# A change to a kernel

A Trainium2 kernel in Tile for eight cores. Each change is traced through the code before it is run; then its result is given, and at the end why.

## The inputs

From the reference program:

~~~python
D_MODEL = 2048
BATCH = 1
SEQ = 256
DEPTH = 1
HEAD_DIM = 128
MOBA_HEADS = D_MODEL // (2 * HEAD_DIM)
MOBA_BLOCK = 256
MOBA_TOPK = 3
MOBA_Q_CHUNK = 64
DIFF_HEADS = D_MODEL // (4 * HEAD_DIM)
DIFF_V_DIM = 2 * HEAD_DIM
DIFF_Q_BLOCK = 128
ROT_DIM = HEAD_DIM // 4
ROPE_THETA = 500000.0
D_FF = 4 * D_MODEL
PLE_DIM = 256
NORM_EPS = 1e-6
MOBA_WIDTH = MOBA_HEADS * HEAD_DIM
DIFF_QK_WIDTH = DIFF_HEADS * 2 * HEAD_DIM
DIFF_V_WIDTH = DIFF_HEADS * DIFF_V_DIM
IN_WIDTH = 3 * MOBA_WIDTH + 2 * DIFF_QK_WIDTH + DIFF_V_WIDTH + 2 * D_MODEL
kernel_name = "hybrid_moba_diffattn_gated_block"
F32 = jnp.float32
_drawn_inputs = setup_float32
def setup_float32(seed: int = 0) -> dict:
    key = jax.random.key(0)
    ks = jax.random.split(key, 24)
    n = lambda k_, shape, s: jax.random.normal(k_, shape, F32) * s
    gain = lambda k_, dim: 1.0 + 0.02 * jax.random.normal(k_, (DEPTH, dim), F32)
    return {
        "x": n(ks[0], (BATCH, SEQ, D_MODEL), 1.0),
        "p": n(ks[1], (DEPTH, BATCH, SEQ, PLE_DIM), 1.0),
        "w_in": n(ks[2], (DEPTH, D_MODEL, IN_WIDTH), D_MODEL ** -0.5),
        "w_br_moba": n(ks[3], (DEPTH, MOBA_WIDTH, D_MODEL), MOBA_WIDTH ** -0.5),
        "w_br_diff": n(ks[4], (DEPTH, DIFF_V_WIDTH, D_MODEL), DIFF_V_WIDTH ** -0.5),
        "w_out": n(ks[5], (DEPTH, D_MODEL, D_MODEL), D_MODEL ** -0.5),
        "lambda_q1": n(ks[6], (DEPTH, HEAD_DIM), 0.1),
        "lambda_k1": n(ks[7], (DEPTH, HEAD_DIM), 0.1),
        "lambda_q2": n(ks[8], (DEPTH, HEAD_DIM), 0.1),
        "lambda_k2": n(ks[9], (DEPTH, HEAD_DIM), 0.1),
        "diff_subln_g": gain(ks[10], DIFF_V_DIM),
        "g_mix_pre": gain(ks[11], D_MODEL),
        "g_mix_post": gain(ks[12], D_MODEL),
        "w_up": n(ks[13], (DEPTH, D_MODEL, D_FF), D_MODEL ** -0.5),
        "w_down": n(ks[14], (DEPTH, D_FF, D_MODEL), D_FF ** -0.5),
        "g_mlp_pre": gain(ks[15], D_MODEL),
        "g_mlp_post": gain(ks[16], D_MODEL),
        "w_ple_proj": n(ks[17], (DEPTH, PLE_DIM, D_MODEL), PLE_DIM ** -0.5),
        "w_ple_gate": n(ks[18], (DEPTH, D_MODEL, D_MODEL), D_MODEL ** -0.5),
        "g_ple_pre": gain(ks[19], D_MODEL),
        "g_ple_post": gain(ks[20], D_MODEL),
    }
def setup_float32(seed=0):
    import zlib
    import numpy as np
    out = dict(_drawn_inputs(seed))
    spreads = {}
    factors = {'diff_subln_g': 4.232,
     'g_mix_post': 4.345,
     'g_mlp_pre': 13.602,
     'g_mlp_post': 19.779,
     'g_ple_pre': 34.001,
     'g_ple_post': 26.587}
    for name, (base, spread) in spreads.items():
        noise = np.random.default_rng([zlib.crc32(name.encode()), seed]).standard_normal(out[name].shape)
        drawn = base * np.exp(spread * noise) if base else spread * noise
        out[name] = __import__('jax').numpy.asarray(drawn.astype(out[name].dtype))
    for name, factor in factors.items():
        out[name] = (out[name] * factor).astype(out[name].dtype)
    return out
def setup_inputs():
    return {k: jnp.asarray(v).astype(jnp.bfloat16) for k, v in setup_float32(0).items()}
~~~

## The kernel

This version passes the check below.

~~~python
import numpy as np
import ml_dtypes
import concourse.bass as bass
from concourse import mybir
F32 = mybir.dt.float32
BF = mybir.dt.bfloat16
ALU = mybir.AluOpType
ACTF = mybir.ActivationFunctionType
AX = mybir.AxisListType
D = 2048
EPS = 1e-6
LAMBDA_INIT = 0.8 - 0.6
SCALE = 128 ** -0.5
CORES = ("core_a", "core_b", "hbm")
def input_shard_spec():
    return {
        "w_br_moba": (None, None, CORES),
        "w_br_diff": (None, None, CORES),
        "w_out": (None, None, CORES),
        "w_up": (None, None, CORES),
        "w_down": (None, CORES, None),
        "w_ple_proj": (None, None, CORES),
        "w_ple_gate": (None, None, CORES),
    }
def _consts():
    half = 16
    inv = 1.0 / (500000.0 ** (np.arange(half, dtype=np.float32) * 2.0 / 32))
    ang = np.arange(256, dtype=np.float32)[:, None] * inv[None, :]
    cs = np.stack([np.cos(ang), np.sin(ang)], axis=1).reshape(2, 128, 2, half)
    f = np.zeros((128, 64 + 128), np.float32)
    f[:, 0:64] = cs.transpose(1, 0, 2, 3).reshape(128, 64)
    p = np.arange(128)
    f[:, 64:192] = (p[:, None] // 8 == p[None, :] // 8).astype(np.float32) / D
    b = np.zeros((128, 256), np.float32)
    b[:, 0:128] = np.eye(128)
    b[:, 128:256] = np.where(p[None, :] <= p[:, None], 0.0, -1e30)
    m = np.zeros((8, 128, 4), np.float32)
    for r in range(8):
        d = 1.0 if r >= 4 else 0.0
        m[r, :] = [d, 1 - d, d * EPS + (1 - d), d / 256.0]
    return f, b.astype(ml_dtypes.bfloat16), m
def kernel(tc, ins, outs):
    nc = tc.nc
    cf, cb, cm = _consts()
    cf_d = nc.inline_tensor(cf, name="cst_f")
    cb_d = nc.inline_tensor(cb, name="cst_b")
    cm_d = nc.inline_tensor(cm, name="cst_m")
    x, out = ins["x"][0], outs[0][0]
    groups = [list(range(8))]
    with (
        tc.sbuf_pool(name="w", bufs=1) as wp,
        tc.sbuf_pool(name="s", bufs=1) as sp,
        tc.psum_pool(name="ps", bufs=5) as pmm,
        tc.psum_pool(name="pt", bufs=3) as ptp,
    ):
        def mm_tile(shape, dt=F32):
            return pmm.tile(shape, dt, tag="mm", name="mm")
        def tp_tile(shape, dt=F32):
            return ptp.tile(shape, dt, tag="tp", name="tp")
        def st(name, shape, dt=F32):
            return sp.tile(shape, dt, name=name)
        recv = {}
        for h in range(2):
            recv["o", h] = st(f"ro{h}", [128, 8, 2, 128], BF)
            recv["m", h] = st(f"rm{h}", [128, 8, 2, 128], BF)
            recv["mo", h] = st(f"rmo{h}", [128, 256], BF)
            recv["u2", h] = st(f"ru2{h}", [128, 8, 2, 8, 16], BF)
            recv["ff", h] = st(f"rff{h}", [128, 8, 256], BF)
            recv["u3", h] = st(f"ru3{h}", [128, 8, 16, 16], BF)
            recv["e", h] = st(f"re{h}", [128, 256], BF)
            recv["f", h] = st(f"rf{h}", [128, 8, 256], BF)
        keys = list(recv)
        pid = nc.sync.partition_id()
        xa = [wp.tile([128, D], BF, name=f"x{h}", tag=f"x{h}") for h in range(2)]
        for h in range(2):
            nc.sync.dma_start(out=xa[h][:], in_=x[h * 128:(h + 1) * 128, :])
        cbt = st("cbt", [128, 256], BF)
        nc.scalar.dma_start(out=cbt[:], in_=cb_d[:, :])
        ident, maskb = cbt[:, 0:128], cbt[:, 128:256]
        gl = st("gl", [22, 128], BF)
        nc.scalar.dma_start(out=gl[0:16, :], in_=ins["g_mix_pre"][0].rearrange("(k p) -> k p", p=128))
        nc.scalar.dma_start(out=gl[16:18, :], in_=ins["diff_subln_g"][0].rearrange("(k p) -> k p", p=128))
        for i, n in enumerate(["lambda_q1", "lambda_k1", "lambda_q2", "lambda_k2"]):
            nc.gpsimd.dma_start(out=gl[18 + i:19 + i, :], in_=ins[n][0:1, :])
        cft = st("cft", [128, 192])
        nc.scalar.dma_start(out=cft[:], in_=cf_d[:, :])
        bones = cft[:, 64:192]
        win = ins["w_in"][0].rearrange("(k p) f -> p k f", p=128)
        base = nc.sync.snap(pid * 256 + (pid // 4) * 2048, min_val=0, max_val=3072 + 768)
        wqkv = wp.tile([128, 16, 768], BF, name="wqkv", tag="wqkv")
        for kc in range(4):
            for s in range(3):
                nc.sync.dma_start(
                    out=wqkv[:, kc * 4:kc * 4 + 4, s * 256:(s + 1) * 256],
                    in_=win[:, kc * 4:kc * 4 + 4, bass.ds(base + s * 1024, 256)],
                )
        wg = wp.tile([128, 16, 512], BF, name="wg", tag="wg")
        for kc in range(2):
            for s in range(2):
                nc.sync.dma_start(
                    out=wg[:, kc * 8:kc * 8 + 8, s * 256:(s + 1) * 256],
                    in_=win[:, kc * 8:kc * 8 + 8, bass.ds(pid * 256 + (6144 + s * 2048), 256)],
                )
        cmt = st("cmt", [128, 4])
        nc.sync.dma_start(out=cmt[:], in_=cm_d[bass.ds(pid, 1), :, :].rearrange("a p f -> (a p) f"))
        m_, m1_, mb_, ms_ = (cmt[:, i:i + 1] for i in range(4))
        wbr = wp.tile([128, 2, 8, 256], BF, name="wbr", tag="wbr")
        for i, n in enumerate(["w_br_moba", "w_br_diff"]):
            nc.sync.dma_start(out=wbr[:, i], in_=ins[n][0].rearrange("(k p) f -> p k f", p=128))
        xs = []
        for h in range(2):
            t = st(f"xs{h}", [128, 256], BF)
            nc.sync.dma_start(out=t[:], in_=x[bass.ds(pid * 16 + h * 128, 16), :].rearrange("t (c f) -> (t c) f", c=8))
            xs.append(t)
        gt = {}
        for n in ["g_mix_post", "g_mlp_pre", "g_mlp_post", "g_ple_pre", "g_ple_post"]:
            gt[n] = st(n, [128, 256], BF)
            nc.scalar.dma_start(
                out=gt[n][:],
                in_=ins[n][0].rearrange("(c f) -> c f", c=8).partition_broadcast(16),
            )
        pt = st("pt", [128, 2, 256], BF)
        nc.scalar.dma_start(out=pt[:], in_=ins["p"][0, 0].rearrange("(h t) f -> t h f", h=2))
        wpp = wp.tile([128, 2, 256], BF, name="wpp")
        nc.scalar.dma_start(out=wpp[:], in_=ins["w_ple_proj"][0].rearrange("(k p) f -> p k f", p=128))
        with tc.collective(replica_groups=groups, shared_outs=[recv[k][:] for k in keys], sems=len(keys)) as cc:
            sem = dict(zip(keys, cc.sems))
            def send(key, src, **pattern):
                inc = cc.remote_dma_broadcast_einops(recv[key][:], src, remote_sem=sem[key], **pattern)
                cc.wait_inc(sem[key], inc, acquire=[recv[key][:]])
            glp = tp_tile([128, 22], BF)
            nc.tensor.transpose(glp[:], gl[:], ident[0:22, 0:22])
            glT = st("glT", [128, 22])
            nc.vector.tensor_copy(out=glT[:], in_=glp[:])
            ones = st("ones", [128, 128])
            nc.vector.memset(ones[:], 1.0)
            eps_t = st("eps_t", [128, 1])
            nc.vector.memset(eps_t[:], EPS)
            nc.scalar.preload_act_table_set("natural_log_exp_and_others")
            def rsqrt(dst, src, bias, scale):
                nc.scalar.activation(dst, src, ACTF.Ln, bias=bias, scale=scale)
                nc.scalar.activation(dst, dst, ACTF.Exp, scale=-0.5)
            xT = [wp.tile([128, 16, 128], BF, name=f"xT{h}") for h in range(2)]
            rstd0, rq, rh = [], [], []
            for h in range(2):
                for b in range(2):
                    tp = tp_tile([128, 8, 128], BF)
                    for k in range(8):
                        kk = b * 8 + k
                        nc.tensor.transpose(tp[:, k], xa[h][:, kk * 128:(kk + 1) * 128], ident)
                    nc.vector.tensor_tensor(
                        out=xT[h][:, b * 8:b * 8 + 8], in0=tp[:],
                        in1=glT[:, b * 8:b * 8 + 8].unsqueeze(2).broadcast_to([128, 8, 128]), op=ALU.mult)
                sq = wp.tile([128, D], BF, name="sqx", tag="wo")
                ss = st(f"ss0{h}", [128, 1])
                nc.scalar.activation(sq[:], xa[h][:], ACTF.Square, accum_out=ss[:])
                r = st(f"r0{h}", [128, 3])
                rsqrt(r[:, 0:1], ss[:], eps_t[:], 1.0 / D)
                nc.vector.tensor_scalar(r[:, 1:2], r[:, 0:1], SCALE, None, ALU.mult)
                nc.vector.tensor_scalar(r[:, 2:3], r[:, 0:1], 0.5, None, ALU.mult)
                rstd0.append(r[:, 0:1]); rq.append(r[:, 1:2]); rh.append(r[:, 2:3])
            wo = wp.tile([128, 16, 256], BF, name="wo", tag="wo")
            for kc in range(2):
                nc.sync.dma_start(out=wo[:, kc * 8:kc * 8 + 8], in_=ins["w_out"][0].rearrange("(k p) f -> p k f", p=128)[:, kc * 8:kc * 8 + 8])
            wup = wp.tile([128, 16, 1024], BF, name="wup")
            for kc in range(8):
                nc.sync.dma_start(out=wup[:, kc * 2:kc * 2 + 2], in_=ins["w_up"][0].rearrange("(k p) f -> p k f", p=128)[:, kc * 2:kc * 2 + 2])
            pr = st("pr", [128, 2])
            nc.vector.tensor_tensor(out=pr[:], in0=glT[:, 18:22:2], in1=glT[:, 19:22:2], op=ALU.mult)
            lp = tp_tile([128, 2])
            nc.tensor.matmul(lp[:], ones[:], pr[:], start=True, stop=True)
            le = st("le", [128, 2])
            nc.scalar.activation(le[:], lp[:], ACTF.Exp)
            lam = st("lam", [128, 1])
            nc.vector.scalar_tensor_tensor(lam[:], le[:, 0:1], LAMBDA_INIT, le[:, 1:2], ALU.add, ALU.subtract)
            mlam = st("mlam", [128, 1])
            nc.vector.tensor_tensor(out=mlam[:], in0=lam[:], in1=m_, op=ALU.mult)
            coef = st("coef", [128, 2, 2])
            nc.vector.memset(coef[:, 0, 0:1], 1.0)
            nc.vector.tensor_copy(out=coef[:, 0, 1:2], in_=m_)
            nc.vector.tensor_scalar(coef[:, 1, 0:1], mlam[:], -1.0, None, ALU.mult)
            nc.vector.tensor_tensor(out=coef[:, 1, 1:2], in0=m1_, in1=mlam[:], op=ALU.subtract)
            geff = st("geff", [128, 2])
            nc.vector.tensor_scalar(geff[:], glT[:, 16:18], 1.0 - LAMBDA_INIT, -1.0, ALU.mult, ALU.add)
            nc.vector.tensor_scalar(geff[:], geff[:], m_, 1.0, ALU.mult, ALU.add)
            onesm = st("onesm", [128, 128], BF)
            nc.vector.tensor_scalar(onesm[:], ones[:], ms_, None, ALU.mult)
            pq = [mm_tile([128, 512]) for h in range(2)]
            pv = [mm_tile([128, 256]) for h in range(2)]
            for k in range(16):
                for h in range(2):
                    nc.tensor.matmul(pq[h][:], xT[h][:, k], wqkv[:, k, 0:512], start=k == 0, stop=k == 15)
                    nc.tensor.matmul(pv[h][:], xT[h][:, k], wqkv[:, k, 512:768], start=k == 0, stop=k == 15)
            qkT, v = [], []
            for h in range(2):
                cs = cft[:, h * 32:h * 32 + 32].rearrange("p (s f) -> p s f", s=2)
                tab = st(f"tab{h}", [128, 2, 4, 16])
                for s in range(2):
                    nc.vector.tensor_scalar(tab[:, s, 0:2], cs[:, s:s + 1].broadcast_to([128, 2, 16]), rq[h], None, ALU.mult)
                    nc.vector.tensor_scalar(tab[:, s, 2:4], cs[:, s:s + 1].broadcast_to([128, 2, 16]), rstd0[h], None, ALU.mult)
                qk = sp.tile([128, 4, 128], BF, name="qk", tag="qk")
                nc.scalar.activation(qk[:, 0:2], pq[h][:, 0:256].rearrange("p (j d) -> p j d", j=2), ACTF.Copy, scale=rq[h])
                nc.scalar.activation(qk[:, 2:4], pq[h][:, 256:512].rearrange("p (j d) -> p j d", j=2), ACTF.Copy, scale=rstd0[h])
                x12 = pq[h][:].rearrange("p (j d) -> p j d", j=4)[:, :, 0:32].rearrange("p j (a f) -> p j a f", a=2)
                tc_ = st(f"tc{h}", [128, 4, 2, 16])
                ts_ = st(f"ts{h}", [128, 4, 2, 16])
                nc.vector.tensor_tensor(out=tc_[:], in0=x12, in1=tab[:, 0].unsqueeze(2).broadcast_to([128, 4, 2, 16]), op=ALU.mult)
                nc.vector.tensor_tensor(out=ts_[:], in0=x12, in1=tab[:, 1].unsqueeze(2).broadcast_to([128, 4, 2, 16]), op=ALU.mult)
                nc.vector.tensor_tensor(out=qk[:, :, 0:16], in0=tc_[:, :, 0], in1=ts_[:, :, 1], op=ALU.subtract)
                nc.vector.tensor_tensor(out=qk[:, :, 16:32], in0=tc_[:, :, 1], in1=ts_[:, :, 0], op=ALU.add)
                vt = st(f"v{h}", [128, 256], BF)
                nc.scalar.activation(vt[:], pv[h][:], ACTF.Copy, scale=rstd0[h])
                v.append(vt)
                tp = tp_tile([128, 4, 128], BF)
                for j in range(4):
                    nc.tensor.transpose(tp[:, j], qk[:, j], ident)
                qT = st(f"qkT{h}", [128, 4, 128], BF)
                nc.vector.tensor_copy(out=qT[:], in_=tp[:])
                qkT.append(qT)
            for h in range(2):
                nk = (h + 1) * 128
                sc = tp_tile([128, 2, 256])
                for j in range(2):
                    for kt in range(h + 1):
                        last = kt == h
                        nc.tensor.matmul(sc[:, j, kt * 128:(kt + 1) * 128], qkT[h][:, j], qkT[kt][:, 2 + j], start=True, stop=not last)
                        if last:
                            nc.tensor.matmul(sc[:, j, kt * 128:(kt + 1) * 128], ident, maskb, start=False, stop=True)
                nm = st(f"nm{h}", [128, 2])
                nc.vector.tensor_reduce(nm[:], sc[:, :, 0:nk], AX.X, ALU.max, negate=True)
                pr_ = st(f"pr{h}", [128, 2, 256], BF)
                l = st(f"l{h}", [128, 2])
                for j in range(2):
                    nc.scalar.activation(pr_[:, j, 0:nk], sc[:, j, 0:nk], ACTF.Exp, bias=nm[:, j:j + 1], accum_out=l[:, j:j + 1])
                rl = st(f"rl{h}", [128, 2])
                nc.vector.reciprocal(rl[:], l[:])
                wc = st(f"wc{h}", [128, 2, 2])
                nc.vector.tensor_tensor(out=wc[:], in0=coef[:], in1=rl[:].unsqueeze(2).broadcast_to([128, 2, 2]), op=ALU.mult)
                dg = sp.tile([128, 2, 2, 128], BF, name="dg", tag="dg")
                for i in range(2):
                    for j in range(2):
                        nc.vector.tensor_scalar(dg[:, i, j], ident, wc[:, i, j:j + 1], None, ALU.mult)
                at = st(f"at{h}", [128, 2, 2, 128], BF)
                for kt in range(h + 1):
                    ap_ = tp_tile([128, 2, 128])
                    for i in range(2):
                        nc.tensor.matmul(ap_[:].rearrange("p a b -> p (a b)"), pr_[:, i, kt * 128:(kt + 1) * 128], dg[:, i].rearrange("p a b -> p (a b)"), start=i == 0, stop=i == 1)
                    nc.vector.tensor_copy(out=at[:, kt], in_=ap_[:])
                po = tp_tile([128, 2, 128])
                for j in range(2):
                    for kt in range(h + 1):
                        nc.tensor.matmul(po[:, j], v[kt][:, j * 128:(j + 1) * 128], at[:, kt, j], start=kt == 0, stop=kt == h)
                so = st(f"so{h}", [128, 2, 128], BF)
                nc.scalar.activation(so[:], po[:], ACTF.Square)
                pss = tp_tile([128, 128])
                for j in range(2):
                    nc.tensor.matmul(pss[:], onesm[:], so[:, j], start=j == 0, stop=j == 1)
                rb = st(f"rb{h}", [128, 128])
                rsqrt(rb[:], pss[:], mb_, 1.0)
                ot = st(f"ot{h}", [128, 2, 128], BF)
                for j in range(2):
                    nc.vector.scalar_tensor_tensor(ot[:, j], po[:, j], geff[:, j:j + 1], rb[:], ALU.mult, ALU.mult)
                send(("o", h), ot[:], repeat="R p j t -> S p R j t")
            gT = []
            for h in range(2):
                pg = mm_tile([128, 512])
                for k in range(16):
                    nc.tensor.matmul(pg[:], xT[h][:, k], wg[:, k], start=k == 0, stop=k == 15)
                th = sp.tile([128, 4, 128], BF, name="th", tag="th")
                nc.scalar.activation(th[:].rearrange("p a b -> p (a b)"), pg[:], ACTF.Tanh, scale=rh[h])
                tp = tp_tile([128, 4, 128], BF)
                for j in range(4):
                    nc.tensor.transpose(tp[:, j], th[:, j], ident)
                g_ = st(f"gT{h}", [128, 4, 128], BF)
                nc.vector.tensor_scalar(g_[:], tp[:], 0.5, 0.5, ALU.mult, ALU.add)
                gT.append(g_)
            ph = []
            for h in range(2):
                tp = tp_tile([128, 2, 128], BF)
                for k in range(2):
                    nc.tensor.transpose(tp[:, k], pt[:, h, k * 128:(k + 1) * 128], ident)
                pT = st(f"pT{h}", [128, 2, 128], BF)
                nc.vector.tensor_copy(out=pT[:], in_=tp[:])
                pp = tp_tile([128, 256])
                for k in range(2):
                    nc.tensor.matmul(pp[:], pT[:, k], wpp[:, k], start=k == 0, stop=k == 1)
                t = st(f"ph{h}", [128, 256])
                nc.scalar.activation(t[:], pp[:], ACTF.Copy, scale=0.5)
                ph.append(t)
            for h in range(2):
                py = [mm_tile([128, 2, 128]) for i in range(2)]
                o = recv["o", h]
                for i in range(2):
                    for j in range(2):
                        for k in range(8):
                            nc.tensor.matmul(py[i][:, j], wbr[:, i, k, j * 128:(j + 1) * 128], o[:, i * 4 + k // 2, k % 2], start=k == 0, stop=k == 7)
                ta = sp.tile([128, 2, 128], F32, name="ta", tag="ta")
                tb = sp.tile([128, 2, 128], F32, name="tb", tag="tb")
                mx = st(f"mx{h}", [128, 2, 128], BF)
                nc.vector.tensor_tensor(out=ta[:], in0=py[0][:], in1=gT[h][:, 0:2], op=ALU.mult)
                nc.vector.tensor_tensor(out=tb[:], in0=py[1][:], in1=gT[h][:, 2:4], op=ALU.mult)
                nc.vector.tensor_tensor(out=mx[:], in0=ta[:], in1=tb[:], op=ALU.add)
                send(("m", h), mx[:], repeat="R p j t -> S p R j t")
            for h in range(2):
                po = mm_tile([128, 256])
                for k in range(16):
                    nc.tensor.matmul(po[:], recv["m", h][:, k // 2, k % 2], wo[:, k], start=k == 0, stop=k == 15)
                mo = st(f"mo{h}", [128, 256], BF)
                nc.vector.tensor_copy(out=mo[:], in_=po[:])
                send(("mo", h), mo[:], rearrange="R (S t) f -> S (t R) f")
            I32 = mybir.dt.int32
            def rsqrt_dve(name, src):
                a = st(name + "a", [128, 1])
                y = st(name + "y", [128, 1])
                t = st(name + "w", [128, 1])
                nc.vector.tensor_scalar(a[:], src, EPS, None, ALU.add)
                nc.vector.tensor_scalar(y[:].bitcast(I32), a[:].bitcast(I32), 1, None, ALU.logical_shift_right)
                nc.vector.tensor_scalar(y[:].bitcast(I32), y[:].bitcast(I32), -1, 0x5F3759DF, ALU.mult, ALU.add)
                for _ in range(3):
                    nc.vector.scalar_tensor_tensor(t[:], y[:], a[:], y[:], ALU.mult, ALU.mult)
                    nc.vector.tensor_scalar(t[:], t[:], -0.5, 1.5, ALU.mult, ALU.add)
                    nc.vector.tensor_tensor(out=y[:], in0=y[:], in1=t[:], op=ALU.mult)
                return y
            def rstd_of(name, src, dve=False):
                sq = sp.tile([128, 256], BF, name="sqj", tag="sqj", bufs=2)
                ss = st(name + "s", [128, 1])
                nc.scalar.activation(sq[:], src, ACTF.Square, accum_out=ss[:])
                pb = tp_tile([128, 1])
                nc.tensor.matmul(pb[:], bones, ss[:], start=True, stop=True)
                if dve:
                    return rsqrt_dve(name, pb[:])
                r = st(name + "r", [128, 1])
                rsqrt(r[:], pb[:], eps_t[:], 1.0)
                return r
            def add_norm(name, src, g, res):
                r = rstd_of(name, src)
                t = sp.tile([128, 256], F32, name="nt", tag="nt", bufs=2)
                nc.vector.scalar_tensor_tensor(t[:], src, r[:], gt[g][:], ALU.mult, ALU.mult)
                hh = st(name + "h", [128, 256])
                nc.vector.tensor_tensor(out=hh[:], in0=t[:], in1=res, op=ALU.add)
                return hh
            def norm_T(name, hh, g, order):
                r = rstd_of(name, hh[:])
                u = sp.tile([128, 2, 128], BF, name="nu", tag="nu", bufs=2)
                nc.vector.scalar_tensor_tensor(u[:].rearrange("p a b -> p (a b)"), hh[:], r[:], gt[g][:], ALU.mult, ALU.mult)
                tp = tp_tile([128, 2, 128], BF)
                for j in range(2):
                    nc.tensor.transpose(tp[:, j], u[:, j], ident)
                uT = st(name + "T", [128, 256], BF)
                if order == "jct":
                    o_ = uT[:].rearrange("p (j c t) -> p j c t", j=2, c=8)
                else:
                    o_ = uT[:].rearrange("p (t c j) -> p j c t", j=2, c=8)
                nc.vector.tensor_copy(out=o_, in_=tp[:].rearrange("p j (t c) -> p j c t", c=8))
                return uT
            h1 = []
            for h in range(2):
                hh = add_norm(f"n1{h}", recv["mo", h][:], "g_mix_post", xs[h][:])
                h1.append(hh)
                uT = norm_T(f"n2{h}", hh, "g_mlp_pre", "jct")
                send(("u2", h), uT[:].rearrange("p (j c t) -> p j c t", j=2, c=8), repeat="R p j c t -> S p R j c t")
            wdnA = wp.tile([128, 6, D], BF, name="wdnA", tag="wqkv")
            wdnB = wp.tile([128, 2, D], BF, name="wdnB", tag="wbr")
            wdn = [wdnA[:, f] if f < 6 else wdnB[:, f - 6] for f in range(8)]
            for kc in range(8):
                nc.sync.dma_start(out=wdn[kc], in_=ins["w_down"][0].rearrange("(k p) f -> p k f", p=128)[:, kc])
            wpg = wp.tile([128, 16, 256], BF, name="wpg", tag="wg")
            for kc in range(2):
                nc.sync.dma_start(out=wpg[:, kc * 8:kc * 8 + 8], in_=ins["w_ple_gate"][0].rearrange("(k p) f -> p k f", p=128)[:, kc * 8:kc * 8 + 8])
            aT = [st(f"aT{h}", [128, 8, 128], BF) for h in range(2)]
            for h in range(2):
                u2 = recv["u2", h]
                for b in range(2):
                    pz = mm_tile([128, 4, 128])
                    for f in range(4):
                        ff = b * 4 + f
                        for k in range(16):
                            nc.tensor.matmul(pz[:, f].rearrange("p (r t) -> p r t", r=8), wup[:, k, ff * 128:(ff + 1) * 128], u2[:, :, k % 2, k // 2], start=k == 0, stop=k == 15)
                    rz = sp.tile([128, 4, 128], BF, name="rz", tag="rz", bufs=2)
                    nc.scalar.activation(rz[:], pz[:], ACTF.Relu)
                    nc.vector.tensor_tensor(out=aT[h][:, b * 4:b * 4 + 4], in0=pz[:], in1=rz[:], op=ALU.mult)
            for h in range(2):
                fo = wp.tile([128, 4, 512], BF, name=f"fo{h}", tag=f"x{h}")
                for n in range(4):
                    pd = mm_tile([128, 512])
                    for f in range(8):
                        nc.tensor.matmul(pd[:], aT[h][:, f], wdn[f][:, n * 512:(n + 1) * 512], start=f == 0, stop=f == 7)
                    if n % 2:
                        nc.vector.tensor_copy(out=fo[:, n], in_=pd[:])
                    else:
                        nc.scalar.copy(fo[:, n], pd[:])
                send(("ff", h), fo[:].rearrange("p n f -> p (n f)"), rearrange="R (S t) (c f) -> S (t c) R f", sizes={"c": 8})
            h2 = []
            for h in range(2):
                pf = mm_tile([128, 256])
                for r in range(8):
                    nc.tensor.matmul(pf[:], ident, recv["ff", h][:, r], start=r == 0, stop=r == 7)
                hh = add_norm(f"n3{h}", pf[:], "g_mlp_post", h1[h][:])
                h2.append(hh)
                uT = norm_T(f"n4{h}", hh, "g_ple_pre", "tcj")
                send(("u3", h), uT[:].rearrange("p (t k) -> p t k", t=16), repeat="R p t k -> S p R t k")
            for h in range(2):
                u3 = recv["u3", h]
                pg = mm_tile([128, 256])
                for k in range(16):
                    nc.tensor.matmul(pg[:], u3[:, :, :, k].rearrange("p r t -> p (r t)"), wpg[:, k], start=k == 0, stop=k == 15)
                th = sp.tile([128, 256], F32, name="pth", tag="nt", bufs=2)
                nc.scalar.activation(th[:], pg[:], ACTF.Tanh, scale=0.5)
                e = st(f"e{h}", [128, 256], BF)
                nc.vector.scalar_tensor_tensor(e[:], th[:], 1.0, ph[h][:], ALU.add, ALU.mult)
                send(("e", h), e[:], rearrange="R (S t) f -> S (t R) f")
            for h in range(2):
                re = recv["e", h]
                r = rstd_of(f"n5{h}", re[:], dve=True)
                t = sp.tile([128, 256], F32, name="nt", tag="nt", bufs=2)
                nc.vector.scalar_tensor_tensor(t[:], re[:], r[:], gt["g_ple_post"][:], ALU.mult, ALU.mult)
                fin = st(f"fin{h}", [128, 256], BF)
                nc.vector.tensor_tensor(out=fin[:], in0=t[:], in1=h2[h][:], op=ALU.add)
                send(("f", h), fin[:], repeat="R p f -> S p R f")
            for h in range(2):
                nc.sync.dma_start(
                    out=out[h * 128:(h + 1) * 128, :].rearrange("(r t) (c f) -> (t c) r f", r=8, c=8),
                    in_=recv["f", h][:],
                )
~~~

## The check

Each version is built for the chip and then run in the instruction-level simulator with its race detector on. The run must end, and the outputs must be finite and agree with the reference within bounds. A version can fail by a data race, a semaphore race, a deadlock, NaN or inf, wrong values, a read of memory that it has not written, or a refusal by the build. The simulator fills memory that was never written with NaN and refuses most reads of bytes that still belong to an earlier tile. Tile gives a tile its slot at its first write; tiles of one tag take their slots in the order in which the code first writes them, while other ready work may be reordered; a deadlock over slots is found when the kernel is built.

## Change 1, to the kernel above

~~~diff
--- before.py
+++ after.py
@@ -70,67 +70,73 @@
             recv["e", h] = st(f"re{h}", [128, 256], BF)
             recv["f", h] = st(f"rf{h}", [128, 8, 256], BF)
         keys = list(recv)
+        flow = []
+        def load(out, in_, depth=None):
+            i = nc.sync.dma_start(out=out, in_=in_)
+            if depth is not None and len(flow) >= depth:
+                tc.add_manual_dep(
+                    i.ins, flow[-depth].ins.name,
+                    mybir.DependencyInfo(mybir.DependencyClass.Sync, mybir.DependencyReason.DATA),
+                    reason="keep the DMA queues short for the exchanges")
+            flow.append(i)
+        def cload(out, in_):
+            nc.gpsimd.dma_start(out=out, in_=in_)
+        cbt = st("cbt", [128, 256], BF)
+        ident, maskb = cbt[:, 0:128], cbt[:, 128:256]
+        gl = st("gl", [16, 128], BF)
+        gl2 = st("gl2", [6, 128], BF)
+        cft = st("cft", [128, 192])
+        bones = cft[:, 64:192]
+        nc.scalar.dma_start(out=cbt[:], in_=cb_d[:, :])
+        nc.scalar.dma_start(out=gl[:], in_=ins["g_mix_pre"][0].rearrange("(k p) -> k p", p=128))
+        xa = [wp.tile([128, D], BF, name=f"x{h}", tag=f"x{h}") for h in range(2)]
+        for b in range(2):
+            for h in range(2):
+                load(xa[h][:, b * 1024:(b + 1) * 1024], x[h * 128:(h + 1) * 128, b * 1024:(b + 1) * 1024])
         pid = nc.sync.partition_id()
-        xa = [wp.tile([128, D], BF, name=f"x{h}", tag=f"x{h}") for h in range(2)]
-        for h in range(2):
-            nc.sync.dma_start(out=xa[h][:], in_=x[h * 128:(h + 1) * 128, :])
-        cbt = st("cbt", [128, 256], BF)
-        nc.scalar.dma_start(out=cbt[:], in_=cb_d[:, :])
-        ident, maskb = cbt[:, 0:128], cbt[:, 128:256]
-        gl = st("gl", [22, 128], BF)
-        nc.scalar.dma_start(out=gl[0:16, :], in_=ins["g_mix_pre"][0].rearrange("(k p) -> k p", p=128))
-        nc.scalar.dma_start(out=gl[16:18, :], in_=ins["diff_subln_g"][0].rearrange("(k p) -> k p", p=128))
+        base = nc.sync.snap(pid * 256 + (pid // 4) * 2048, min_val=0, max_val=3072 + 768)
+        cload(cft[:], cf_d[:, :])
+        cload(gl2[0:2, :], ins["diff_subln_g"][0].rearrange("(k p) -> k p", p=128))
         for i, n in enumerate(["lambda_q1", "lambda_k1", "lambda_q2", "lambda_k2"]):
-            nc.gpsimd.dma_start(out=gl[18 + i:19 + i, :], in_=ins[n][0:1, :])
-        cft = st("cft", [128, 192])
-        nc.scalar.dma_start(out=cft[:], in_=cf_d[:, :])
-        bones = cft[:, 64:192]
+            cload(gl2[2 + i:3 + i, :], ins[n][0:1, :])
+        gt = {}
+        for n in ["g_mix_post", "g_mlp_pre", "g_mlp_post", "g_ple_pre", "g_ple_post"]:
+            gt[n] = st(n, [128, 256], BF)
+            cload(gt[n][:], ins[n][0].rearrange("(c f) -> c f", c=8).partition_broadcast(16))
+        pt = st("pt", [128, 2, 256], BF)
+        cload(pt[:], ins["p"][0, 0].rearrange("(h t) f -> t h f", h=2))
+        wpp = wp.tile([128, 2, 256], BF, name="wpp")
+        cload(wpp[:], ins["w_ple_proj"][0].rearrange("(k p) f -> p k f", p=128))
         win = ins["w_in"][0].rearrange("(k p) f -> p k f", p=128)
-        base = nc.sync.snap(pid * 256 + (pid // 4) * 2048, min_val=0, max_val=3072 + 768)
         wqkv = wp.tile([128, 16, 768], BF, name="wqkv", tag="wqkv")
         for kc in range(4):
             for s in range(3):
-                nc.sync.dma_start(
-                    out=wqkv[:, kc * 4:kc * 4 + 4, s * 256:(s + 1) * 256],
-                    in_=win[:, kc * 4:kc * 4 + 4, bass.ds(base + s * 1024, 256)],
-                )
+                load(wqkv[:, kc * 4:kc * 4 + 4, s * 256:(s + 1) * 256],
+                     win[:, kc * 4:kc * 4 + 4, bass.ds(base + s * 1024, 256)])
+        cmt = st("cmt", [128, 4])
+        load(cmt[:], cm_d[bass.ds(pid, 1), :, :].rearrange("a p f -> (a p) f"))
+        m_, m1_, mb_, ms_ = (cmt[:, i:i + 1] for i in range(4))
         wg = wp.tile([128, 16, 512], BF, name="wg", tag="wg")
         for kc in range(2):
             for s in range(2):
-                nc.sync.dma_start(
-                    out=wg[:, kc * 8:kc * 8 + 8, s * 256:(s + 1) * 256],
-                    in_=win[:, kc * 8:kc * 8 + 8, bass.ds(pid * 256 + (6144 + s * 2048), 256)],
-                )
-        cmt = st("cmt", [128, 4])
-        nc.sync.dma_start(out=cmt[:], in_=cm_d[bass.ds(pid, 1), :, :].rearrange("a p f -> (a p) f"))
-        m_, m1_, mb_, ms_ = (cmt[:, i:i + 1] for i in range(4))
+                load(wg[:, kc * 8:kc * 8 + 8, s * 256:(s + 1) * 256],
+                     win[:, kc * 8:kc * 8 + 8, bass.ds(pid * 256 + (6144 + s * 2048), 256)])
         wbr = wp.tile([128, 2, 8, 256], BF, name="wbr", tag="wbr")
         for i, n in enumerate(["w_br_moba", "w_br_diff"]):
-            nc.sync.dma_start(out=wbr[:, i], in_=ins[n][0].rearrange("(k p) f -> p k f", p=128))
+            load(wbr[:, i], ins[n][0].rearrange("(k p) f -> p k f", p=128), 3)
         xs = []
         for h in range(2):
             t = st(f"xs{h}", [128, 256], BF)
-            nc.sync.dma_start(out=t[:], in_=x[bass.ds(pid * 16 + h * 128, 16), :].rearrange("t (c f) -> (t c) f", c=8))
+            load(t[:], x[bass.ds(pid * 16 + h * 128, 16), :].rearrange("t (c f) -> (t c) f", c=8), 3)
             xs.append(t)
-        gt = {}
-        for n in ["g_mix_post", "g_mlp_pre", "g_mlp_post", "g_ple_pre", "g_ple_post"]:
-            gt[n] = st(n, [128, 256], BF)
-            nc.scalar.dma_start(
-                out=gt[n][:],
-                in_=ins[n][0].rearrange("(c f) -> c f", c=8).partition_broadcast(16),
-            )
-        pt = st("pt", [128, 2, 256], BF)
-        nc.scalar.dma_start(out=pt[:], in_=ins["p"][0, 0].rearrange("(h t) f -> t h f", h=2))
-        wpp = wp.tile([128, 2, 256], BF, name="wpp")
-        nc.scalar.dma_start(out=wpp[:], in_=ins["w_ple_proj"][0].rearrange("(k p) f -> p k f", p=128))
         with tc.collective(replica_groups=groups, shared_outs=[recv[k][:] for k in keys], sems=len(keys)) as cc:
             sem = dict(zip(keys, cc.sems))
             def send(key, src, **pattern):
                 inc = cc.remote_dma_broadcast_einops(recv[key][:], src, remote_sem=sem[key], **pattern)
                 cc.wait_inc(sem[key], inc, acquire=[recv[key][:]])
-            glp = tp_tile([128, 22], BF)
-            nc.tensor.transpose(glp[:], gl[:], ident[0:22, 0:22])
-            glT = st("glT", [128, 22])
+            glp = tp_tile([128, 16], BF)
+            nc.tensor.transpose(glp[:], gl[:], ident[0:16, 0:16])
+            glT = st("glT", [128, 16])
             nc.vector.tensor_copy(out=glT[:], in_=glp[:])
             ones = st("ones", [128, 128])
             nc.vector.memset(ones[:], 1.0)
@@ -140,10 +146,16 @@
             def rsqrt(dst, src, bias, scale):
                 nc.scalar.activation(dst, src, ACTF.Ln, bias=bias, scale=scale)
                 nc.scalar.activation(dst, dst, ACTF.Exp, scale=-0.5)
+            def sigmoid(dst, src, neg_scale, n):
+                ex = wp.tile([128, 512], F32, name="ex", tag="x1")
+                nc.vector.tensor_scalar(ex[:, 0:n], src, neg_scale, 43.0, ALU.mult, ALU.min)
+                nc.scalar.activation(ex[:, 0:n], ex[:, 0:n], ACTF.Exp)
+                nc.scalar.activation(ex[:, 0:n], ex[:, 0:n], ACTF.Ln, bias=1.0)
+                nc.scalar.activation(dst, ex[:, 0:n], ACTF.Exp, scale=-1.0)
             xT = [wp.tile([128, 16, 128], BF, name=f"xT{h}") for h in range(2)]
             rstd0, rq, rh = [], [], []
-            for h in range(2):
-                for b in range(2):
+            for b in range(2):
+                for h in range(2):
                     tp = tp_tile([128, 8, 128], BF)
                     for k in range(8):
                         kk = b * 8 + k
@@ -151,22 +163,28 @@
                     nc.vector.tensor_tensor(
                         out=xT[h][:, b * 8:b * 8 + 8], in0=tp[:],
                         in1=glT[:, b * 8:b * 8 + 8].unsqueeze(2).broadcast_to([128, 8, 128]), op=ALU.mult)
+            for h in range(2):
                 sq = wp.tile([128, D], BF, name="sqx", tag="wo")
                 ss = st(f"ss0{h}", [128, 1])
                 nc.scalar.activation(sq[:], xa[h][:], ACTF.Square, accum_out=ss[:])
                 r = st(f"r0{h}", [128, 3])
                 rsqrt(r[:, 0:1], ss[:], eps_t[:], 1.0 / D)
                 nc.vector.tensor_scalar(r[:, 1:2], r[:, 0:1], SCALE, None, ALU.mult)
-                nc.vector.tensor_scalar(r[:, 2:3], r[:, 0:1], 0.5, None, ALU.mult)
+                nc.vector.tensor_scalar(r[:, 2:3], r[:, 0:1], -1.0, None, ALU.mult)
                 rstd0.append(r[:, 0:1]); rq.append(r[:, 1:2]); rh.append(r[:, 2:3])
             wo = wp.tile([128, 16, 256], BF, name="wo", tag="wo")
             for kc in range(2):
-                nc.sync.dma_start(out=wo[:, kc * 8:kc * 8 + 8], in_=ins["w_out"][0].rearrange("(k p) f -> p k f", p=128)[:, kc * 8:kc * 8 + 8])
-            wup = wp.tile([128, 16, 1024], BF, name="wup")
-            for kc in range(8):
-                nc.sync.dma_start(out=wup[:, kc * 2:kc * 2 + 2], in_=ins["w_up"][0].rearrange("(k p) f -> p k f", p=128)[:, kc * 2:kc * 2 + 2])
+                load(wo[:, kc * 8:kc * 8 + 8], ins["w_out"][0].rearrange("(k p) f -> p k f", p=128)[:, kc * 8:kc * 8 + 8], 2)
+            wup = [wp.tile([128, 16, 256], BF, name=f"wup{q}") for q in range(4)]
+            for q in range(4):
+                for kc in range(2):
+                    load(wup[q][:, kc * 8:kc * 8 + 8], ins["w_up"][0].rearrange("(k p) f -> p k f", p=128)[:, kc * 8:kc * 8 + 8, q * 256:(q + 1) * 256], 2)
+            glp2 = tp_tile([128, 6], BF)
+            nc.tensor.transpose(glp2[:], gl2[:], ident[0:6, 0:6])
+            glT2 = st("glT2", [128, 6])
+            nc.vector.tensor_copy(out=glT2[:], in_=glp2[:])
             pr = st("pr", [128, 2])
-            nc.vector.tensor_tensor(out=pr[:], in0=glT[:, 18:22:2], in1=glT[:, 19:22:2], op=ALU.mult)
+            nc.vector.tensor_tensor(out=pr[:], in0=glT2[:, 2:6:2], in1=glT2[:, 3:6:2], op=ALU.mult)
             lp = tp_tile([128, 2])
             nc.tensor.matmul(lp[:], ones[:], pr[:], start=True, stop=True)
             le = st("le", [128, 2])
@@ -181,7 +199,7 @@
             nc.vector.tensor_scalar(coef[:, 1, 0:1], mlam[:], -1.0, None, ALU.mult)
             nc.vector.tensor_tensor(out=coef[:, 1, 1:2], in0=m1_, in1=mlam[:], op=ALU.subtract)
             geff = st("geff", [128, 2])
-            nc.vector.tensor_scalar(geff[:], glT[:, 16:18], 1.0 - LAMBDA_INIT, -1.0, ALU.mult, ALU.add)
+            nc.vector.tensor_scalar(geff[:], glT2[:, 0:2], 1.0 - LAMBDA_INIT, -1.0, ALU.mult, ALU.add)
             nc.vector.tensor_scalar(geff[:], geff[:], m_, 1.0, ALU.mult, ALU.add)
             onesm = st("onesm", [128, 128], BF)
             nc.vector.tensor_scalar(onesm[:], ones[:], ms_, None, ALU.mult)
@@ -267,12 +285,12 @@
                 for k in range(16):
                     nc.tensor.matmul(pg[:], xT[h][:, k], wg[:, k], start=k == 0, stop=k == 15)
                 th = sp.tile([128, 4, 128], BF, name="th", tag="th")
-                nc.scalar.activation(th[:].rearrange("p a b -> p (a b)"), pg[:], ACTF.Tanh, scale=rh[h])
+                sigmoid(th[:].rearrange("p a b -> p (a b)"), pg[:], rh[h], 512)
                 tp = tp_tile([128, 4, 128], BF)
                 for j in range(4):
                     nc.tensor.transpose(tp[:, j], th[:, j], ident)
                 g_ = st(f"gT{h}", [128, 4, 128], BF)
-                nc.vector.tensor_scalar(g_[:], tp[:], 0.5, 0.5, ALU.mult, ALU.add)
+                nc.vector.tensor_copy(out=g_[:], in_=tp[:])
                 gT.append(g_)
             ph = []
             for h in range(2):
@@ -285,7 +303,7 @@
                 for k in range(2):
                     nc.tensor.matmul(pp[:], pT[:, k], wpp[:, k], start=k == 0, stop=k == 1)
                 t = st(f"ph{h}", [128, 256])
-                nc.scalar.activation(t[:], pp[:], ACTF.Copy, scale=0.5)
+                nc.scalar.activation(t[:], pp[:], ACTF.Copy)
                 ph.append(t)
             for h in range(2):
                 py = [mm_tile([128, 2, 128]) for i in range(2)]
@@ -308,27 +326,12 @@
                 mo = st(f"mo{h}", [128, 256], BF)
                 nc.vector.tensor_copy(out=mo[:], in_=po[:])
                 send(("mo", h), mo[:], rearrange="R (S t) f -> S (t R) f")
-            I32 = mybir.dt.int32
-            def rsqrt_dve(name, src):
-                a = st(name + "a", [128, 1])
-                y = st(name + "y", [128, 1])
-                t = st(name + "w", [128, 1])
-                nc.vector.tensor_scalar(a[:], src, EPS, None, ALU.add)
-                nc.vector.tensor_scalar(y[:].bitcast(I32), a[:].bitcast(I32), 1, None, ALU.logical_shift_right)
-                nc.vector.tensor_scalar(y[:].bitcast(I32), y[:].bitcast(I32), -1, 0x5F3759DF, ALU.mult, ALU.add)
-                for _ in range(3):
-                    nc.vector.scalar_tensor_tensor(t[:], y[:], a[:], y[:], ALU.mult, ALU.mult)
-                    nc.vector.tensor_scalar(t[:], t[:], -0.5, 1.5, ALU.mult, ALU.add)
-                    nc.vector.tensor_tensor(out=y[:], in0=y[:], in1=t[:], op=ALU.mult)
-                return y
-            def rstd_of(name, src, dve=False):
+            def rstd_of(name, src):
                 sq = sp.tile([128, 256], BF, name="sqj", tag="sqj", bufs=2)
                 ss = st(name + "s", [128, 1])
                 nc.scalar.activation(sq[:], src, ACTF.Square, accum_out=ss[:])
                 pb = tp_tile([128, 1])
                 nc.tensor.matmul(pb[:], bones, ss[:], start=True, stop=True)
-                if dve:
-                    return rsqrt_dve(name, pb[:])
                 r = st(name + "r", [128, 1])
                 rsqrt(r[:], pb[:], eps_t[:], 1.0)
                 return r
@@ -363,10 +366,10 @@
             wdnB = wp.tile([128, 2, D], BF, name="wdnB", tag="wbr")
             wdn = [wdnA[:, f] if f < 6 else wdnB[:, f - 6] for f in range(8)]
             for kc in range(8):
-                nc.sync.dma_start(out=wdn[kc], in_=ins["w_down"][0].rearrange("(k p) f -> p k f", p=128)[:, kc])
+                load(wdn[kc], ins["w_down"][0].rearrange("(k p) f -> p k f", p=128)[:, kc], 2)
             wpg = wp.tile([128, 16, 256], BF, name="wpg", tag="wg")
             for kc in range(2):
-                nc.sync.dma_start(out=wpg[:, kc * 8:kc * 8 + 8], in_=ins["w_ple_gate"][0].rearrange("(k p) f -> p k f", p=128)[:, kc * 8:kc * 8 + 8])
+                load(wpg[:, kc * 8:kc * 8 + 8], ins["w_ple_gate"][0].rearrange("(k p) f -> p k f", p=128)[:, kc * 8:kc * 8 + 8], 2)
             aT = [st(f"aT{h}", [128, 8, 128], BF) for h in range(2)]
             for h in range(2):
                 u2 = recv["u2", h]
@@ -375,7 +378,7 @@
                     for f in range(4):
                         ff = b * 4 + f
                         for k in range(16):
-                            nc.tensor.matmul(pz[:, f].rearrange("p (r t) -> p r t", r=8), wup[:, k, ff * 128:(ff + 1) * 128], u2[:, :, k % 2, k // 2], start=k == 0, stop=k == 15)
+                            nc.tensor.matmul(pz[:, f].rearrange("p (r t) -> p r t", r=8), wup[ff // 2][:, k, (ff % 2) * 128:(ff % 2) * 128 + 128], u2[:, :, k % 2, k // 2], start=k == 0, stop=k == 15)
                     rz = sp.tile([128, 4, 128], BF, name="rz", tag="rz", bufs=2)
                     nc.scalar.activation(rz[:], pz[:], ACTF.Relu)
                     nc.vector.tensor_tensor(out=aT[h][:, b * 4:b * 4 + 4], in0=pz[:], in1=rz[:], op=ALU.mult)
@@ -405,13 +408,13 @@
                 for k in range(16):
                     nc.tensor.matmul(pg[:], u3[:, :, :, k].rearrange("p r t -> p (r t)"), wpg[:, k], start=k == 0, stop=k == 15)
                 th = sp.tile([128, 256], F32, name="pth", tag="nt", bufs=2)
-                nc.scalar.activation(th[:], pg[:], ACTF.Tanh, scale=0.5)
+                sigmoid(th[:], pg[:], -1.0, 256)
                 e = st(f"e{h}", [128, 256], BF)
-                nc.vector.scalar_tensor_tensor(e[:], th[:], 1.0, ph[h][:], ALU.add, ALU.mult)
+                nc.vector.tensor_tensor(out=e[:], in0=th[:], in1=ph[h][:], op=ALU.mult)
                 send(("e", h), e[:], rearrange="R (S t) f -> S (t R) f")
             for h in range(2):
                 re = recv["e", h]
-                r = rstd_of(f"n5{h}", re[:], dve=True)
+                r = rstd_of(f"n5{h}", re[:])
                 t = sp.tile([128, 256], F32, name="nt", tag="nt", bufs=2)
                 nc.vector.scalar_tensor_tensor(t[:], re[:], r[:], gt["g_ple_post"][:], ALU.mult, ALU.mult)
                 fin = st(f"fin{h}", [128, 256], BF)
~~~

### Trace

**Step 1. The hunks in order.**
- Hunk 1, loads: `load` (sync queue, optional manual dependency), `cload` (gpsimd queue). `gl` becomes [16,128] and `gl2` [6,128] is new. `xa` is loaded in column halves. `cmt` moves ahead of `wg`; `gt`, `pt`, `wpp`, `cft` move to gpsimd. `wbr` and `xs` get depth 3. `glp`/`glT` shrink to 16 columns.
- Hunk 2: `sigmoid` with tile `ex`, pool `wp`, tag `x1`; the xT loop becomes b outer, h inner.
- Hunk 3: Square loop split off; `r[:, 2:3]` takes factor -1.0; `wo` loads get depth 2; `wup` becomes four [128,16,256] tiles; `glp2`, `glT2` are new; `pr` reads `glT2`.
- Hunk 4: `geff` reads `glT2[:, 0:2]`.
- Hunks 5, 6: gate sigmoid, `gT` a plain copy, `ph` without 0.5.
- Hunk 7: `rsqrt_dve` removed.
- Hunks 8, 9: `wdn`, `wpg` with depth 2; `wup[ff // 2]`.
- Hunk 10: PLE sigmoid, `e` as a product, n5 through ScalarE.

**Step 2. Can the manual dependencies form a cycle?** `flow[-depth]` is read before `flow.append(i)`. Before `wbr`, flow holds 4 + 12 + 1 + 4 = 21 entries. wbr[0] is index 21 and waits on 18, a `wg` load; wbr[1] waits on 19; xs[0] on 20; xs[1], index 24, on 21. The first `wo` load, index 25, waits on 23, and the second on 24. The last `wpg` load waits on the load two before it. Every edge points to an earlier load on the same queue, so these edges alone close no cycle. Slot waits join them: `wo` needs the `sqx` tiles released, which needs only `xa`; `wdnA` needs the qkv matmuls; `wdnB` needs the `py` matmuls, which need `wbr` and the `o` exchange; `wpg` needs the gate matmuls. None of these waits on a later load.

**Step 3. Does every constant reach its reader?** `gl[:]` takes 16 rows from `g_mix_pre`. `gl2` rows 0:2 come from `diff_subln_g` and rows 2, 3, 4, 5 from q1, k1, q2, k2. The transpose `glp2[:], gl2[:], ident[0:6, 0:6]` gives columns 0 to 5; six is even, so the Trainium skill's PSUM page, on two-byte transposes filling whole words in pairs, does no harm. `glT2[:, 2:6:2]` is columns 2 and 4, q1 and q2; `3:6:2` is 3 and 5, k1 and k2. The last dot products match the old 18:22 layout. `geff` reads 0 and 1. No read of `glT` beyond column 15 remains.

**Step 4. The gpsimd DMAs.** `cft` is fp32 to fp32, the others bf16 to bf16, and no transpose is asked. The destinations are whole SBUF tiles with partitions in dim 0. `gt` repeats only its source, 16 times. All are legal on that queue, and Tile waits for them at their readers.

**Step 5. xT order and halves.** Trip b=0,h=0 transposes columns 0 to 1023 of `xa[0]`; b=0,h=1 those of `xa[1]`; b=1,h=1 ends with kk = 15. Both column halves are written by separate loads before the Square over all 2048. `tp` rotates over three slots, each freed by its multiply.

**Step 6. Are the weight indices right?** ff=0 takes `wup[0]` columns 0:128; ff=3 takes `wup[1]` columns 128:256, global 384:512; ff=7 takes `wup[3]` columns 128:256, global 896:1024. The loads put `q*256:(q+1)*256` into `wup[q]`, for k 0:8 and 8:16. It agrees.

**Step 7. Sigmoid arithmetic.** For the gate `neg_scale` is -rstd, so ex = min(-z, 43), then exp, then ln(1 + exp(-z)), then exp of its negative: 1/(1+exp(-z)). The old value was 0.5·tanh(z/2)+0.5, the same function, and `gT` is now a copy. At the cap exp(43) is about 4.7e18, finite; for large z, exp goes to 0, ln(1) is 0, result 1. For PLE, (tanh+1)·0.5·p becomes sigmoid·p, with `ph` unscaled. `tensor_scalar` has one PSUM tensor, an fp32 [128,1] scalar and an immediate, writing fp32 to SBUF. `bias=1.0` is an immediate; the ScalarE page allows immediate scale and bias. Exp and Ln share the preloaded set, so no function is missing.

**Step 8. Tag `x1`, one slot.** The first writes follow: `xa[1]`, `ex` (gate h=0), `ex` (gate h=1), `fo1`, `ex` (PLE h=0), `ex` (PLE h=1). The slot is 4096 bytes and `ex` uses 2048. `xa[1]` is freed by its transposes and Square. Gate `ex` h=0 is freed by its last Exp into `th`, without needing h=1. `fo1` needs both gate tiles freed, and they are upstream of its data. PLE `ex` needs `fo1` freed by the ("ff",1) send, which does not depend on PLE. No cycle. PLE writes 0:256 and reads 0:256, so no stale half is read.

**Step 9. Can PLE `ex` overwrite `fo1` while it is still being sent?** This is new: no earlier send source had its slot reused. `cc.wait_inc(sem[key], inc, ...)` waits for arrivals here, not for the local outgoing read. PLE h=0 data needs `u3` half 0, which does not prove ff half 1 has left. The ordering must therefore come from the tile's release, which depends on all accessors of `fo1`, the send among them through its `src` operand. Tile makes a DMA reader's completion part of that. How the collective registers the read lies behind `remote_dma_broadcast_einops`, a line not printed; on the printed lines the release covers it, with some doubt left.

**Step 10. PSUM and ScalarE neighbours.** Gate `pg` is the fifth `mm` tile after two `pq` and two `pv`; h=1 takes a slot freed by q/k work already upstream. `pg` is now released by the VectorE `tensor_scalar`. n5's `r` comes from `rsqrt(r[:], pb[:], eps_t[:], 1.0)`, as in the other norms, so the removed integer route leaves no reader.

**Step 11. Space.** Receives 51,200; `wp` 107,520; larger `s` tiles about 50,960 plus `gl2` 256; small ones at 32-byte padding about 1,360. Total about 211,296 against about 212,800. The growth is about 128 bytes: `gl2` and `glT2` added, `glT` smaller, six small DVE tiles gone, two `r` tiles added. It fits.

**Step 12. Weighing.** Values, indices, slots and the load chain hold. The riskiest access is the PLE write of `ex` over `fo1`, closed by the tile release waiting on every accessor, the send included. If that release missed the outgoing read, a data race would come first. The forecast is a pass.

Verdict before the run: it passes the check (chance of passing: 76 in 100).

### Result

The version passed the check.

## Why change 1 passed

A near version produced NaN or inf:

~~~text
concourse.bass_interp.WorkerFailure: Worker process crashed during simulation: 1 (exit code 1), 2 (exit code 1), 3 (exit code 1), 4 (exit code 1), 5 (exit code 1), 6 (exit code 1), 7 (exit code 1), 8 (exit code 1)
Worker 1 raised bass_rust.NonfiniteError: dt.float32@mm_1209_set:[[256, 128], [1, 256]]_acted has 108 nonfinite elements, 0.32958984375%
(The other workers' errors are in this exception's `raised`, and on stderr.)
~~~

From that version to this one:

~~~diff
--- before.py
+++ after.py
@@ -149,6 +149,6 @@
             def sigmoid(dst, src, neg_scale, n):
                 ex = wp.tile([128, 512], F32, name="ex", tag="x1")
-                nc.scalar.activation(ex[:, 0:n], src, ACTF.Exp, scale=neg_scale)
-                nc.vector.tensor_scalar(ex[:, 0:n], ex[:, 0:n], 1e18, None, ALU.min)
+                nc.vector.tensor_scalar(ex[:, 0:n], src, neg_scale, 43.0, ALU.mult, ALU.min)
+                nc.scalar.activation(ex[:, 0:n], ex[:, 0:n], ACTF.Exp)
                 nc.scalar.activation(ex[:, 0:n], ex[:, 0:n], ACTF.Ln, bias=1.0)
                 nc.scalar.activation(dst, ex[:, 0:n], ACTF.Exp, scale=-1.0)
~~~

The easiest break was the new exponential on the PLE gate logits. Change 1 calls `sigmoid(th[:], pg[:], -1.0, 256)`. In the version that passes, `nc.vector.tensor_scalar(ex[:, 0:n], src, neg_scale, 43.0, ALU.mult, ALU.min)` caps the argument before any `ACTF.Exp`, so the result stays near 4.7e18. `Ln` with `bias=1.0` and the final `Exp` then remain finite.

The near version ran `ACTF.Exp` on `src` first and applied `ALU.min` with 1e18 only afterwards. Its message names a float32 `mm` source with pattern `[[256, 128], [1, 256]]` and 108 nonfinite elements. 108 of 128 × 256 = 32768 is the reported 0.32958984375%. That shape fits the PLE `pg`; the gate `pg` is 512 wide. The message prints no call line, but the diff changes only `sigmoid`, and the PLE `pg` is the only 256-wide `mm` tile passed to it. The inputs support it: `g_ple_pre` is multiplied by 34.001, which widens the logits, and fp32 exp overflows once its argument passes about 88.7.

The deciding rule comes from fp32 range and the message: the run rejects a nonfinite activation result, so a later minimum comes too late. On a chip, whether that minimum would have turned the infinity into 1e18 is not run.

The trace in hindsight. Step 7 decided it: it reads the result as min(-z, 43) and finds exp(43) finite. It did not ask what an uncapped PLE logit would do, and step 12 ranked the reuse of `fo1`'s slot as riskier. Step 4 is false in one clause: the destinations are not all whole tiles, since `cload(gl2[0:2, :], ...)` and `cload(gl2[2 + i:3 + i, :], ...)` write row slices of `gl2`; together they fill its six rows, so nothing follows from it. Step 7 names a [128,1] scalar, which holds for the gate only; the PLE call passes the immediate -1.0. Step 9 says that `wait_inc` waits for arrivals, but the call itself waits for nothing. The space sum recounts to 211,296 of about 212,800 bytes, and the load indices 21 to 26 hold. Step 9 rested on the unprinted `remote_dma_broadcast_einops`. The pass shows that no race was reported on `fo1` in the simulator; it settles nothing about the chip. Step 9 is right that `wait_inc` does not cover the local outgoing read: the call only declares that the semaphore will gain a count, and this core's later accesses of the buffers in `acquire=` wait for that count.

To carry over. When tanh is replaced by a sigmoid built from Exp and Ln, check that the argument is capped before the first Exp, using the spread of the logits that the scaled gains allow; a minimum on the result comes after the infinity.
